# A change to a kernel

A Trainium2 kernel in Tile for eight cores. Each change is traced through the code before it is run; then its result is given, and at the end why.

## The inputs

From the reference program:

~~~python
D_MODEL = 2048
BATCH = 1
SEQ = 256
DEPTH = 1
CHUNK = 64
Q_BLOCK = 128
MIX_WIDTH = D_MODEL
MLA_HEADS = 8
MLA_Q_RANK = 512
MLA_KV_RANK = 256
MLA_NOPE_DIM = 128
MLA_ROPE_DIM = 64
MLA_V_DIM = 128
FOX_HEADS = 8
FOX_HEAD_DIM = 128
D_FF = 5632
MACARON_WEIGHT = 0.5
ROPE_THETA = 10000.0
EPS = 1e-6
N_MOD = 9
FOX_WIDTH = FOX_HEADS * FOX_HEAD_DIM
IN_SIZES = (MLA_Q_RANK, MLA_KV_RANK, MLA_ROPE_DIM, FOX_WIDTH, FOX_WIDTH, FOX_WIDTH, FOX_HEADS)
IN_WIDTH = sum(IN_SIZES)
IN_OFFSETS = tuple(int(v) for v in np.cumsum(IN_SIZES)[:-1])
kernel_name = "hybrid_mla_fox_macaron_adaln_block"
_drawn_inputs = setup_float32
def setup_float32(seed: int = 0) -> dict:
    key = jax.random.key(0)
    ks = jax.random.split(key, 32)
    f32 = jnp.float32
    L, D = DEPTH, D_MODEL
    def w(k, shape, fan_in, mult=1.0):
        return jax.random.normal(k, shape, f32) * (mult * fan_in ** -0.5)
    def gain(k, dim):
        return 1.0 + 0.05 * jax.random.normal(k, (L, dim), f32)
    return {
        "x": jax.random.normal(ks[0], (BATCH, SEQ, D), f32),
        "c": jax.random.normal(ks[1], (BATCH, D), f32),
        "w_ada": w(ks[2], (L, D, N_MOD * D), D, 0.5),
        "b_ada": 0.02 * jax.random.normal(ks[3], (L, N_MOD * D), f32),
        "g_ffn1_pre": gain(ks[4], D),
        "g_ffn1_post": gain(ks[5], D),
        "w1_gate": w(ks[6], (L, D, D_FF), D),
        "w1_up": w(ks[7], (L, D, D_FF), D),
        "w1_down": w(ks[8], (L, D_FF, D), D_FF),
        "g_mix_pre": gain(ks[9], D),
        "g_mix_post": gain(ks[10], D),
        "w_in": w(ks[11], (L, D, IN_WIDTH), D),
        "b_forget": jax.random.uniform(ks[12], (L, FOX_HEADS), f32, 1.0, 4.0),
        "g_q_a": gain(ks[13], MLA_Q_RANK),
        "w_uq": w(ks[14], (L, MLA_Q_RANK, MLA_HEADS * (MLA_NOPE_DIM + MLA_ROPE_DIM)), MLA_Q_RANK),
        "g_kv_a": gain(ks[15], MLA_KV_RANK),
        "w_ukv": w(ks[16], (L, MLA_KV_RANK, MLA_HEADS * (MLA_NOPE_DIM + MLA_V_DIM)), MLA_KV_RANK),
        "w_o": w(ks[17], (L, MIX_WIDTH, D), MIX_WIDTH),
        "g_ffn2_pre": gain(ks[18], D),
        "g_ffn2_post": gain(ks[19], D),
        "w2_gate": w(ks[20], (L, D, D_FF), D),
        "w2_up": w(ks[21], (L, D, D_FF), D),
        "w2_down": w(ks[22], (L, D_FF, D), D_FF),
    }
def setup_float32(seed=0):
    import zlib
    import numpy as np
    out = dict(_drawn_inputs(seed))
    spreads = {}
    factors = {'g_ffn1_pre': 5.306,
     'g_ffn1_post': 6.992,
     'g_mix_pre': 3.447,
     'g_mix_post': 3.882,
     'g_q_a': 8.0,
     'g_kv_a': 6.447,
     'g_ffn2_pre': 5.647,
     'g_ffn2_post': 8.0}
    for name, (base, spread) in spreads.items():
        noise = np.random.default_rng([zlib.crc32(name.encode()), seed]).standard_normal(out[name].shape)
        drawn = base * np.exp(spread * noise) if base else spread * noise
        out[name] = __import__('jax').numpy.asarray(drawn.astype(out[name].dtype))
    for name, factor in factors.items():
        out[name] = (out[name] * factor).astype(out[name].dtype)
    return out
def setup_inputs():
    return {k: jnp.asarray(v).astype(jnp.bfloat16) for k, v in setup_float32(0).items()}
~~~

## The kernel

This version passes the check below.

~~~python
import math
import numpy as np
import ml_dtypes
import concourse.bass as bass
from concourse import mybir
F32 = mybir.dt.float32
BF = mybir.dt.bfloat16
FH = mybir.dt.float16
AF = mybir.ActivationFunctionType
OP = mybir.AluOpType
AX = mybir.AxisListType
P = 128
D = 2048
KD = 16
NF = 6
EPS = 1e-6
WINDOW = 4
NEG = -1e30
def input_shard_spec():
    a = ("core_a", "core_b", "hbm")
    spec = {}
    for n in ("w1_gate", "w1_up", "w2_gate", "w2_up"):
        spec[n] = (None, None, a)
    for n in ("w1_down", "w2_down"):
        spec[n] = (None, a, None)
    return spec
def _consts():
    i = np.arange(P)
    ident = np.eye(P)
    chunk = np.where((i[None, :] // 64) <= (i[:, None] // 64), 0.0, NEG)
    causal = np.where(i[None, :] <= i[:, None], 0.0, NEG)
    cb = np.concatenate([ident, chunk, causal], axis=1).astype(ml_dtypes.bfloat16)
    s = -math.sqrt(128.0)
    tri = np.where(i[:, None] <= i[None, :], s, 0.0)
    u = np.concatenate([tri, np.full((P, P), s)], axis=1)
    half = 32
    inv = (np.float32(10000.0) ** (-np.arange(half, dtype=np.float32) / np.float32(half))).astype(np.float32)
    ang = np.arange(256, dtype=np.float32)[:, None] * inv[None, :]
    cos, sin = np.cos(ang).T, np.sin(ang).T
    c64 = np.concatenate([cos, cos], 0)
    s64 = np.concatenate([-sin, sin], 0)
    t2 = np.concatenate([c64, s64], 0)
    cf = t2.astype(np.float32)
    return cb, cf
def kernel(tc, ins, outs):
    nc = tc.nc
    out = outs[0]
    G = [list(range(8))]
    cbn, cfn = _consts()
    cb_d = nc.inline_tensor(cbn, name="cb")
    cf_d = nc.inline_tensor(cfn, name="cf")
    import contextlib
    with contextlib.ExitStack() as st:
        sb = st.enter_context(tc.sbuf_pool(name="sb", bufs=1))
        wk = st.enter_context(tc.sbuf_pool(name="wk", bufs=2))
        wad = st.enter_context(tc.sbuf_pool(name="wad", bufs=6))
        w1p = st.enter_context(tc.sbuf_pool(name="w1p", bufs=1))
        pg = st.enter_context(tc.psum_pool(name="pg", bufs=3))
        py = st.enter_context(tc.psum_pool(name="py", bufs=2))
        ps = st.enter_context(tc.psum_pool(name="ps", bufs=3))
        def T(shape, dt, name):
            return sb.tile(shape, dt, name=name, tag=name)
        def W(shape, dt, name):
            return wk.tile(shape, dt, name=name, tag=name)
        def V(shape, dt, name):
            return w1p.tile(shape, dt, name=name, tag=name)
        nc.scalar.preload_act_table_set("natural_log_exp_and_others")
        epst = T([P, 1], F32, "epst")
        nc.vector.memset(epst[:], EPS)
        def rsqrt(o, i, scale):
            nc.scalar.activation(o, i, AF.Ln, bias=epst[:], scale=scale)
            nc.scalar.activation(o, o, AF.Exp, scale=-0.5)
        def silu_mul(o, g, u, n):
            e = W([P, P], F32, "sg")
            nc.scalar.activation(e[0:n, :], g, AF.Exp, scale=-1.0)
            nc.scalar.activation(e[0:n, :], e[0:n, :], AF.Ln, bias=1.0)
            nc.scalar.activation(e[0:n, :], e[0:n, :], AF.Exp, scale=-1.0)
            nc.vector.tensor_mul(e[0:n, :], e[0:n, :], g)
            nc.vector.tensor_mul(o, e[0:n, :], u)
        st.enter_context(tc.manual_schedule(engines={mybir.EngineType.PE, mybir.EngineType.SP}))
        yrecv = [[T([P, 8, 256], FH, f"yrecv{i}{a}") for a in range(2)] for i in range(2)]
        hall = [[T([P, 8, 256], FH, f"hall{i}{a}") for a in range(2)] for i in range(2)]
        vsets = [[0, 1], [2, 4], [3], [5, 7], [6], [8]]
        modall = [T([P, 8, len(v) * 2], F32, f"modall{i}") for i, v in enumerate(vsets)]
        qall = [T([P, 4, 128], FH, f"qall{a}") for a in range(2)]
        kvall = [T([P, 2, 128], FH, f"kvall{a}") for a in range(2)]
        peall = [T([64, 128], FH, f"peall{a}") for a in range(2)]
        shared = [t[:] for l in (*yrecv, *hall) for t in l] + [t[:] for t in (*modall, *qall, *kvall, *peall)]
        nsem = 6 + 8 + 4 + 2
        ccst = st.enter_context(contextlib.ExitStack())
        cc = ccst.enter_context(tc.collective(replica_groups=G, shared_outs=shared, sems=nsem))
        semi = iter(cc.sems)
        def gather(dst, src, pattern):
            s = next(semi)
            i = cc.remote_dma_broadcast_einops(dst, src, remote_sem=s, repeat=pattern)
            cc.wait_inc(s, i, acquire=[dst])
        heavy = []
        gates = []
        def load(dst, src):
            i = nc.sync.dma_start(out=dst, in_=src)
            if len(heavy) >= WINDOW:
                tc.add_manual_dep(i.ins, heavy[-WINDOW].ins.name,
                                  mybir.DependencyInfo(mybir.DependencyClass.Sync, mybir.DependencyReason.DATA), reason="window")
            for gi in gates:
                tc.add_manual_dep(i.ins, gi.name, mybir.DependencyInfo(mybir.DependencyClass.Sync, mybir.DependencyReason.DATA), reason="gate")
            gates.clear()
            heavy.append(i)
            return i
        cb = T([P, 3 * P], BF, "cb")
        nc.scalar.dma_start(out=cb[:], in_=cb_d[:, :])
        ident = cb[:, 0:P]
        identh_t = T([P, P], FH, "identh")
        nc.vector.tensor_copy(out=identh_t[:], in_=ident)
        identh = identh_t[:]
        chunkm = cb[:, P:2 * P]
        causalm = cb[:, 2 * P:3 * P]
        onesb_t = T([P, P], BF, "onesb")
        nc.vector.memset(onesb_t[:], 1.0)
        onesb = onesb_t[:]
        o256 = T([P, P], BF, "o256")
        nc.vector.memset(o256[:], 1.0 / 256)
        o512 = T([P, P], BF, "o512")
        nc.vector.memset(o512[:], 1.0 / 512)
        onesf_t = T([P, P], F32, "onesf")
        nc.vector.memset(onesf_t[:], 1.0)
        onesf = onesf_t[:]
        par = T([112, P], BF, "par")
        names = ["g_ffn1_pre", "g_ffn1_post", "g_mix_pre", "g_mix_post", "g_ffn2_pre", "g_ffn2_post"]
        nc.scalar.dma_start(out=par[0:16, :], in_=ins["c"][0, :].rearrange("(k p) -> k p", p=P))
        bown = T([9, 2, P], BF, "bown")
        bv = ins["b_ada"][0, :].rearrange("(j x) -> j x", j=9)
        x_tok = [wk.tile([P, D], BF, name="xtok", tag="big4") for a in range(2)]
        for a in range(2):
            load(x_tok[a][:], ins["x"][0, a * P:(a + 1) * P, :])
        pid = nc.sync.partition_id()
        pidv = nc.vector.partition_id()
        for n, name in enumerate(names):
            nc.gpsimd.dma_start(out=par[16 + n * 16:32 + n * 16, :], in_=ins[name][0, :].rearrange("(k p) -> k p", p=P))
        def load_ada(j):
            tt = []
            for h in range(2):
                t = wad.tile([P, 8, 256], BF, name="wada", tag="wada")
                tt.append(t)
                for e in range(2):
                    r0 = h * 1024 + e * 512
                    src = ins["w_ada"][0, r0:r0 + 512, bass.ds(pid * 256 + j * D, 256)]
                    load(t[:, e * 4:(e + 1) * 4, :], src.rearrange("(k p) c -> p k c", p=P))
            return tt
        wa = {0: load_ada(0), 1: load_ada(1)}
        nc.sync.dma_start(out=bown[:].rearrange("j c p -> j (c p)"), in_=bv[:, bass.ds(pid * 256, 256)])
        wA = T([P, KD, 768], BF, "wA")
        wB = T([P, KD, 640], BF, "wB")
        wd = T([P, 6, D], BF, "wd")
        nc.gpsimd.memset(wd[64:128, 2, :], 0.0)
        hT = [T([P, 6, P], FH, f"hT{a}") for a in range(2)]
        for a in range(2):
            nc.gpsimd.memset(hT[a][64:128, 2, :], 0.0)
        def load_gu(pre, nm, c0, n, t, off, kp):
            src = ins[f"{pre}_{nm}"][0, :, c0:c0 + n].rearrange("(k p) c -> p k c", p=P)
            for k in range(0, KD, kp):
                load(t[:, k:k + kp, off:off + n], src[:, k:k + kp, :])
        def load_d(pre, g):
            c = slice(g * 512, (g + 1) * 512)
            src = ins[f"{pre}_down"]
            load(wd[:, 0:2, c], src[0, 0:256, c].rearrange("(f p) c -> p f c", p=P))
            load(wd[0:64, 2, c], src[0, 256:320, c])
            load(wd[:, 3:5, c], src[0, 320:576, c].rearrange("(f p) c -> p f c", p=P))
            load(wd[:, 5, c], src[0, 576:704, c])
        def load_ffn(pre, extra={}):
            parts = [("gate", 0, 320, wA, 0, 4), ("up", 0, 256, wB, 0, 4), ("up", 256, 448, wA, 320, 2), ("gate", 320, 384, wB, 256, 2)]
            for n, pt in enumerate(parts):
                load_gu(pre, *pt)
                if n in extra:
                    extra[n]()
            for g in range(4):
                load_d(pre, g)
        xo = T([32, D], BF, "xo")
        for a in range(2):
            nc.sync.dma_start(out=xo[a * 16:(a + 1) * 16, :], in_=ins["x"][0, bass.ds(pid * 16 + a * P, 16), :])
        cf = T([P, 2 * P], F32, "cf")
        nc.sync.dma_start(out=cf[:], in_=cf_d[:, :])
        load_ffn("w1")
        pT_ps = ps.tile([P, 112], BF, name="pT_ps", tag="ps")
        nc.tensor.transpose(pT_ps[:, 0:16], par[0:16, :], ident[0:16, 0:16])
        cond = T([P, 16], FH, "cond")
        ce = T([P, 16], F32, "ce")
        nc.scalar.activation(ce[:], pT_ps[:, 0:16], AF.Exp, scale=-1.0)
        nc.vector.tensor_scalar(out=ce[:], in0=ce[:], scalar1=1.0, scalar2=None, op0=OP.add)
        nc.vector.reciprocal(out=ce[:], in_=ce[:])
        nc.vector.tensor_mul(cond[:], ce[:], pT_ps[:, 0:16])
        pT2 = ps.tile([P, 112], BF, name="pT2", tag="ps")
        nc.tensor.transpose(pT2[:, :], par[:, :], ident[0:112, 0:112])
        gains = T([P, 6, 16], F32, "gains")
        nc.vector.tensor_copy(out=gains[:].rearrange("p a b -> p (a b)"), in_=pT2[:, 16:112])
        badaT = T([P, 9, 2], F32, "badaT")
        def load_bias():
            bT = ps.tile([P, 2, 10], BF, name="bT", tag="ps")
            for c in range(2):
                nc.tensor.transpose(bT[:, c, 0:9], bown[:, c, :], ident[0:9, 0:9])
            nc.vector.tensor_copy(out=badaT[:].rearrange("p j c -> p c j"), in_=bT[:, :, 0:9])
        rope2 = cf[:, :]
        modown = {}
        def modvec(j):
            i = [i for i, v in enumerate(vsets) if j in v][0]
            if i not in modown:
                modown[i] = W([P, 2 * len(vsets[i])], F32, f"modown{i}")
            n = vsets[i].index(j)
            pm = ps.tile([P, 2], F32, name="pm", tag="ps")
            for c in range(2):
                for k in range(KD):
                    nc.tensor.matmul(pm[:, c:c + 1], lhsT=wa[j][k // 8][:, k % 8, c * P:(c + 1) * P],
                                     rhs=cond[:, k:k + 1], start=(k == 0), stop=(k == KD - 1))
            if j == 0:
                load_bias()
            nc.vector.tensor_add(modown[i][:, 2 * n:2 * n + 2], pm[:], badaT[:, j, :])
        def modsend(i):
            gather(modall[i][:], modown[i][:], "R p f -> S p R f")
        def mods(i):
            for j in vsets[i]:
                modvec(j)
            modsend(i)
        def mvec(j):
            for i, vs in enumerate(vsets):
                if j in vs:
                    n = vs.index(j)
                    return modall[i][:, :, 2 * n:2 * n + 2]
        def gain(i):
            return gains[:, i, :].rearrange("p (r c) -> p r c", c=2)
        def make_B(j_sc, gi, name):
            t = T([P, 8, 2], F32, name)
            nc.vector.scalar_tensor_tensor(out=t[:], in0=mvec(j_sc), scalar=1.0, in1=gain(gi), op0=OP.add, op1=OP.mult)
            return t[:].rearrange("p r c -> p (r c)")
        def make_A(j, gi, wgt, name):
            t = T([P, 8, 2], F32, name)
            nc.vector.scalar_tensor_tensor(out=t[:], in0=mvec(j), scalar=float(wgt), in1=gain(gi), op0=OP.mult, op1=OP.mult)
            return t[:].rearrange("p r c -> p (r c)")
        def make_S(j, name):
            t = T([P, 8, 2], F32, name)
            nc.vector.tensor_copy(out=t[:], in_=mvec(j))
            return t[:].rearrange("p r c -> p (r c)")
        xnT = [T([P, KD, P], FH, f"xnT{a}") for a in range(2)]
        h1 = xnT
        dgs = []
        for a in range(2):
            ss = W([P, 1], F32, "ss")
            junk = xnT[a][:].rearrange("p k t -> p (k t)").bitcast(BF)
            nc.scalar.activation(junk, x_tok[a][:], AF.Square, accum_out=ss[:])
            rs = W([P, 1], F32, "rs")
            rsqrt(rs[:], ss[:], 1.0 / D)
            dg = W([P, P], FH, "dg")
            nc.vector.tensor_scalar(out=dg[:], in0=ident, scalar1=rs[:], scalar2=None, op0=OP.mult)
            dgs.append(dg)
        def xprep(a, g):
            tp = py.tile([P, 4, P], F32, name="tp", tag="yp")
            for kk in range(4):
                k = g * 4 + kk
                nc.tensor.matmul(tp[:, kk, :], lhsT=x_tok[a][:, k * P:(k + 1) * P], rhs=dgs[a][:], start=True, stop=True)
            if g % 2 == 0:
                nc.scalar.copy(out=xnT[a][:, g * 4:(g + 1) * 4, :], in_=tp[:])
            else:
                nc.vector.tensor_copy(out=xnT[a][:, g * 4:(g + 1) * 4, :], in_=tp[:])
        xT = [T([P, KD, 16], F32, f"xT{a}") for a in range(2)]
        xx = [T([P, 16], F32, f"xx{a}") for a in range(2)]
        def own_x():
            tpo = ps.tile([P, KD, 32], BF, name="tpo", tag="ps")
            for k in range(KD):
                nc.tensor.transpose(tpo[:, k, :], xo[:, k * P:(k + 1) * P], ident[0:32, 0:32])
            for a in range(2):
                nc.vector.tensor_copy(out=xT[a][:], in_=tpo[:, :, a * 16:(a + 1) * 16])
        def own_xx():
            for a in range(2):
                sq = w1p.tile([P, 1, KD, 16], BF, name="xsq", tag="s3")
                nc.scalar.activation(sq[:, 0, :, :], xT[a][:], AF.Square)
                pst = colsums(sq[:], 1)
                nc.vector.tensor_copy(out=xx[a][:], in_=pst[:, 0, :])
        def warm(n):
            t = py.tile([P, 4, P], F32, name="warm", tag="yp")
            for _ in range(n):
                nc.tensor.matmul(t[:].rearrange("p a b -> p (a b)"), lhsT=ident, rhs=x_tok[0][:, 0:512], start=True, stop=True)
        for g in range(4):
            xprep(0, g)
        modvec(0)
        xprep(1, 0)
        xprep(1, 1)
        modvec(1)
        modsend(0)
        xprep(1, 2)
        xprep(1, 3)
        own_x()
        warm(5)
        B1 = make_B(1, 0, "B1")
        S1 = make_S(0, "S1")
        for a in range(2):
            for k in range(KD):
                if k % 4 == 2:
                    nc.scalar.activation(h1[a][:, k, :], xnT[a][:, k, :], AF.Identity, bias=S1[:, k:k + 1], scale=B1[:, k:k + 1])
                else:
                    (nc.gpsimd if k % 4 == 3 else nc.vector).tensor_scalar(
                        out=h1[a][:, k, :], in0=xnT[a][:, k, :], scalar1=B1[:, k:k + 1], scalar2=S1[:, k:k + 1], op0=OP.mult, op1=OP.add)
        def gate_up(f, hk, a):
            t = pg.tile([P, 2, P], F32, name="gu", tag="gu")
            gu_mm(f, hk, t, 0)
            gu_mm(f, hk, t, 1)
            gu_act(f, a, t)
        def gate_up_split(f, hk, a):
            t = pg.tile([P, 2, P], F32, name="gu", tag="gu")
            gu_mm(f, hk, t, 0)
            def rest():
                gu_mm(f, hk, t, 1)
                gu_act(f, a, t)
            return rest
        def gate_up2(hkf):
            tt = [pg.tile([P, 4, P], F32, name="gu2", tag="gu") for _ in range(2)]
            for a in range(2):
                for f in range(2):
                    gu_mm(f, hkf(a), tt[f][:, 2 * a:2 * a + 2, :], 0)
            for f in range(2):
                for a in range(2):
                    gu_mm(f, hkf(a), tt[f][:, 2 * a:2 * a + 2, :], 1)
                for a in range(2):
                    gu_act(f, a, tt[f][:, 2 * a:2 * a + 2, :])
        def gu_mm(f, hk, t, w):
            def mm(u, lf):
                for k in range(KD):
                    nc.tensor.matmul(t[:, u, :], lhsT=lf(k), rhs=hk(k), start=(k == 0), stop=(k == KD - 1))
            if f < 2:
                if w == 0:
                    mm(0, lambda k: wA[:, k, f * P:(f + 1) * P])
                else:
                    mm(1, lambda k: wB[:, k, f * P:(f + 1) * P])
            elif f == 2:
                if w == 0:
                    mm(0, lambda k: wA[:, k, 256:384])
            elif w == 0:
                mm(1, lambda k: wA[:, k, f * P:(f + 1) * P])
            else:
                mm(0, lambda k: wB[:, k, (f - 1) * P:f * P])
        def gu_act(f, a, t):
            if f == 2:
                silu_mul(hT[a][0:64, f, :], t[0:64, 0, :], t[64:128, 0, :], 64)
            else:
                silu_mul(hT[a][:, f, :], t[:, 0, :], t[:, 1, :], P)
        def proj_out(i, a, terms, fill=None, evac=None):
            ysend = wk.tile([P, 8, KD, 16], FH, name="ysend", tag="big4")
            for g in range(4):
                t = py.tile([P, 4, P], F32, name="yp", tag="yp")
                for jj in range(4):
                    dk = g * 4 + jj
                    for n, (lf, rhs) in enumerate(terms):
                        nc.tensor.matmul(t[:, jj, :], lhsT=lf(dk), rhs=rhs, start=(n == 0), stop=(n == len(terms) - 1))
                src = t[:].rearrange("p k (s t) -> p k s t", s=8)
                dst = ysend[:, :, g * 4:(g + 1) * 4, :].rearrange("p s k t -> p k s t")
                (evac or (nc.scalar.copy if g % 2 == 0 else nc.vector.tensor_copy))(out=dst, in_=src)
                if g % 2 == 1:
                    h = g // 2
                    s = next(semi)
                    o = yrecv[i][a][:, :, h * 128:(h + 1) * 128]
                    inc = cc.remote_dma_broadcast_einops(o, ysend[:, :, h * 8:(h + 1) * 8, :].rearrange("p s k t -> p s (k t)"),
                                                         remote_sem=s, rearrange="R p S f -> S p R f")
                    cc.wait_inc(s, inc, acquire=[o])
                if fill:
                    fill(g)
            return yrecv[i][a]
        def go(g, n=1):
            for _ in range(n):
                next(g, None)
        def reduce(yr):
            yp = ps.tile([P, KD, 16], F32, name="ysum", tag="ps")
            for h in range(2):
                for r in range(8):
                    nc.tensor.matmul(yp[:, h * 8:(h + 1) * 8, :].rearrange("p k t -> p (k t)"), lhsT=identh,
                                     rhs=yr[:, r, h * 128:(h + 1) * 128], start=(r == 0), stop=(r == 7))
            return yp
        def bk(v):
            return v.unsqueeze(2).to_broadcast([P, KD, 16])
        def bt(v):
            return v.unsqueeze(1).to_broadcast([P, KD, 16])
        def colsums(sq, n):
            pst = ps.tile([P, n, 16], F32, name="pst", tag="ps")
            for k in range(KD):
                nc.tensor.matmul(pst[:], lhsT=onesb, rhs=sq[:, :, k, :], start=(k == 0), stop=(k == KD - 1))
            return pst
        def exchange(yr, a, A, B, S, i, after=None):
            x, x2 = xT[a], xx[a]
            y = reduce(yr)
            s3 = V([P, 3, KD, 16], BF, "s3")
            t = V([P, KD, 16], F32, "yA")
            nc.scalar.activation(s3[:, 0, :, :], y[:], AF.Square)
            nc.vector.tensor_mul(t[:], y[:], bk(A))
            nc.scalar.activation(s3[:, 2, :, :], t[:], AF.Square)
            nc.vector.tensor_mul(s3[:, 1, :, :], x[:], t[:])
            yield
            pst = colsums(s3, 3)
            xb = V([P, KD, 16], F32, "xb")
            nc.vector.tensor_mul(xb[:], x[:], bk(B))
            tb = V([P, KD, 16], F32, "tb")
            nc.vector.tensor_mul(tb[:], t[:], bk(B))
            r = W([P, 16], F32, "r")
            rsqrt(r[:], pst[:, 0, :], 1.0 / D)
            u = W([P, 16], F32, "u")
            nc.vector.tensor_mul(u[:], pst[:, 2, :], r[:])
            nc.vector.scalar_tensor_tensor(out=u[:], in0=pst[:, 1, :], scalar=2.0, in1=u[:], op0=OP.mult, op1=OP.add)
            nc.vector.tensor_mul(u[:], u[:], r[:])
            nc.vector.tensor_add(x2[:], u[:], x2[:])
            r2 = W([P, 16], F32, "r2")
            rsqrt(r2[:], x2[:], 1.0 / D)
            nc.vector.tensor_mul(tb[:], tb[:], bt(r[:]))
            nc.vector.tensor_add(xb[:], xb[:], tb[:])
            nc.vector.tensor_mul(xb[:], xb[:], bt(r2[:]))
            ho = W([P, KD, 16], FH, "ho")
            last = nc.vector.tensor_add(ho[:], xb[:], bk(S))
            gather(hall[i][a][:], ho[:].rearrange("p k t -> p (k t)"), "R p f -> S p R f")
            with tc.issue_after(last.ins):
                nc.vector.tensor_mul(t[:], t[:], bt(r[:]))
                nc.vector.tensor_add(x[:], x[:], t[:])
            if after:
                after(last.ins)
            yield
        def hk_of(i, a):
            v = hall[i][a][:].rearrange("p r (k t) -> p r k t", t=16)
            return lambda k: v[:, :, k, :]
        def down(i, a, fill=None, evac=None):
            return proj_out(i, a, [((lambda dk, f=f: wd[:, f, dk * P:(dk + 1) * P]), hT[a][:, f, :]) for f in range(6)], fill, evac)
        wi = T([P, KD, 512], BF, "wi")
        wf = T([P, KD, 8], BF, "wf")
        w_in = ins["w_in"]
        def ld_in(c0, off, n):
            src = w_in[0, :, off].rearrange("(k p) c -> p k c", p=P)
            kp = 4 if n == 128 else 8 if n == 64 else 16
            for k in range(0, KD, kp):
                load(wi[:, k:k + kp, c0:c0 + n], src[:, k:k + kp, :])
        def load_mixer():
            nc.gpsimd.memset(wi[:, :, 105:128], 0.0)
            ld_in(0, bass.ds(pid * 64, 64), 64)
            ld_in(64, bass.ds(pid * 32 + 512, 32), 32)
            ld_in(97, bass.ds(pid * 8 + 768, 8), 8)
            nc.sync.dma_start(out=wf[:], in_=w_in[0, :, 3904:3912].rearrange("(k p) c -> p k c", p=P))
            wraw = wad.tile([P, 8, 256], BF, name="wraw", tag="wada")
            v = ins["w_uq"][0].rearrange("(p j) c -> p j c", j=4)
            nc.sync.dma_start(out=wraw[:, 0:4, 0:192], in_=v[:, :, bass.ds(pid * 192, 192)])
            nc.sync.dma_start(out=wraw[:, 0:4, 192:224], in_=v[:, :, bass.ds(pid * 192 + 160, 32)])
            nc.sync.dma_start(out=wraw[:, 0:4, 224:256], in_=v[:, :, bass.ds(pid * 192 + 128, 32)])
            v = ins["w_ukv"][0].rearrange("(p j) c -> p j c", j=2)
            nc.sync.dma_start(out=wraw[:, 4:6, :], in_=v[:, :, bass.ds(pid * 256, 256)])
            wuq = T([P, 4, 256], FH, "wuq")
            wkv = T([P, 2, 256], FH, "wkv")
            gq = T([P, 4], BF, "gq")
            nc.sync.dma_start(out=gq[:], in_=ins["g_q_a"][0, :].rearrange("(p j) -> p j", j=4))
            gkv = T([P, 2], BF, "gkv")
            nc.sync.dma_start(out=gkv[:], in_=ins["g_kv_a"][0, :].rearrange("(p j) -> p j", j=2))
            bf_ = T([P, 2], BF, "bf_")
            nc.sync.dma_start(out=bf_[96:97, 0:1], in_=ins["b_forget"][0:1, bass.ds(pid, 1)])
            for n in (2, 0, 1):
                ld_in(128 + n * 128, bass.ds(pid * 128 + 832 + n * 1024, 128), 128)
            wo = T([P, 2, D], BF, "wo")
            def load_wo():
              for n in range(2):
                for c in range(0, D, 1024):
                    load(wo[:, n, c:c + 1024], ins["w_o"][0, bass.ds(pid * 128 + n * 1024, 128), c:c + 1024])
            gqf = T([P, 6], F32, "gqf")
            bsel = T([P, 1], F32, "bsel")
            def prep(after):
                with tc.issue_after(after):
                    nc.vector.tensor_copy(out=wi[:, :, 96:97], in_=wf[:, :, bass.ds(pidv, 1)])
                    nc.vector.tensor_copy(out=bsel[96:97, :], in_=bf_[96:97, 0:1])
                    nc.vector.tensor_copy(out=gqf[:, 0:4], in_=gq[:])
                    nc.vector.tensor_copy(out=gqf[:, 4:6], in_=gkv[:])
                    for j in range(4):
                        nc.vector.tensor_scalar(out=wuq[:, j, :], in0=wraw[:, j, :], scalar1=gqf[:, j:j + 1], scalar2=None, op0=OP.mult)
                    for j in range(2):
                        nc.vector.tensor_scalar(out=wkv[:, j, :], in0=wraw[:, 4 + j, :], scalar1=gqf[:, 4 + j:5 + j], scalar2=None, op0=OP.mult)
            return wuq, wkv, wo, bsel, prep, load_wo
        def h1k(a):
            return lambda k: h1[a][:, k, :]
        gate_up2(h1k)
        for j in (2, 4, 3):
            wa[j] = load_ada(j)
        wuq, wkv, wo, bsel, prep, load_wo = load_mixer()
        gate_up(2, h1k(0), 0)
        gate_up(2, h1k(1), 1)
        for f in (3, 4, 5):
            gate_up(f, h1k(0), 0)
        own_xx()
        gate_up(3, h1k(1), 1)
        yrA = down(0, 0)
        gate_up(4, h1k(1), 1)
        modvec(2)
        modvec(4)
        modsend(1)
        gate_up(5, h1k(1), 1)
        modvec(3)
        modsend(2)
        A1, B2, S2 = make_A(2, 1, 0.5, "A1"), make_B(4, 2, "B2"), make_S(3, "S2")
        exA = exchange(yrA, 0, A1, B2, S2, 0, prep)
        go(exA)
        yrB = down(0, 1, lambda g: go(exA) if g == 0 else None, evac=nc.scalar.copy)
        load_wo()
        exB = exchange(yrB, 1, A1, B2, S2, 0)
        for j in (5, 7):
            wa[j] = load_ada(j)
        load_ffn("w2", {0: lambda: wa.update({6: load_ada(6)}), 3: lambda: wa.update({8: load_ada(8)})})
        kfT, vf, kn, kr, vm, lgf, nrow = [], [], [], [], [], [], []
        SCM = 1.0 / math.sqrt(192.0)
        SCF = 1.0 / math.sqrt(128.0)
        def softmax_p(S, n, scale):
            w = n * P
            mx = W([P, 1], F32, "mx")
            nc.vector.reduce_max(out=mx[:], in_=S[:, 0:w], axis=AX.X)
            nm = W([P, 1], F32, "nm")
            nc.vector.tensor_scalar(out=nm[:], in0=mx[:], scalar1=-scale, scalar2=None, op0=OP.mult)
            pr = V([P, 256], F32, "pr")
            sm = W([P, 1], F32, "sm")
            nc.scalar.activation(pr[:, 0:w], S[:, 0:w], AF.Exp, bias=nm[:], scale=scale, accum_out=sm[:])
            rc = W([P, 1], F32, "rc")
            nc.vector.reciprocal(out=rc[:], in_=sm[:])
            pb = W([P, 256], FH, "pb")
            nc.vector.tensor_scalar(out=pb[:, 0:w], in0=pr[:, 0:w], scalar1=rc[:], scalar2=None, op0=OP.mult)
            return pb
        def attend(pb, n, vs):
            pt = ps.tile([P, 2, P], FH, name="pt", tag="ps")
            for b in range(n):
                nc.tensor.transpose(pt[:, b, :], pb[:, b * P:(b + 1) * P], identh)
            pT = V([P, 2, P], FH, "pT")
            nc.vector.tensor_copy(out=pT[:, 0:n, :], in_=pt[:, 0:n, :])
            po = ps.tile([P, P], F32, name="po", tag="ps")
            for b in range(n):
                nc.tensor.matmul(po[:], lhsT=vs[b], rhs=pT[:, b, :], start=(b == 0), stop=(b == n - 1))
            oT = W([P, P], FH, "oT")
            nc.scalar.copy(out=oT[:], in_=po[:])
            return oT
        def mixer_half(a):
            hk = hk_of(0, a)
            def projT(c0, n):
                t = pg.tile([P, 2, P], F32, name="gu", tag="gu")
                for k in range(KD):
                    nc.tensor.matmul(t[0:n, 0, :], lhsT=wi[:, k, c0:c0 + n], rhs=hk(k), start=(k == 0), stop=(k == KD - 1))
                return t
            t = projT(0, 128)
            lat = V([105, P], FH, "lat")
            nc.vector.tensor_copy(out=lat[:], in_=t[0:105, 0, :])
            f96 = slice(96, 97)
            z = V([P, P], F32, "z")
            nc.vector.tensor_scalar(out=z[f96, :], in0=t[f96, 0, :], scalar1=bsel[f96, :], scalar2=None, op0=OP.add)
            s = next(semi)
            inc = cc.remote_dma_broadcast_einops(qall[a][:], lat[0:64, :], remote_sem=s, repeat="R (i j) f -> S (R i) j f", sizes={"j": 4})
            inc += cc.remote_dma_broadcast_einops(kvall[a][:], lat[64:96, :], remote_sem=s, repeat="R (i j) f -> S (R i) j f", sizes={"j": 2})
            inc += cc.remote_dma_broadcast_einops(peall[a][:], lat[97:105, :], remote_sem=s, repeat="R p f -> S (R p) f")
            cc.wait_inc(s, inc, acquire=[qall[a][:], kvall[a][:], peall[a][:]])
            yield
            t = projT(384, 128)
            vT = V([P, P], FH, "vT")
            nc.vector.tensor_copy(out=vT[:], in_=t[:, 0, :])
            tv = ps.tile([P, P], FH, name="tv", tag="ps")
            nc.tensor.transpose(tv[:], vT[:], identh)
            v = T([P, P], FH, f"vf{a}")
            nc.vector.tensor_copy(out=v[:], in_=tv[:])
            vf.append(v)
            yield
            az = V([P, P], F32, "az")
            nc.scalar.activation(az[f96, :], z[f96, :], AF.Abs)
            nc.scalar.activation(az[f96, :], az[f96, :], AF.Exp, scale=-1.0)
            nc.scalar.activation(az[f96, :], az[f96, :], AF.Ln, bias=1.0)
            nc.vector.scalar_tensor_tensor(out=z[f96, :], in0=z[f96, :], scalar=0.0, in1=az[f96, :], op0=OP.min, op1=OP.subtract)
            nc.vector.tensor_scalar(out=z[f96, :], in0=z[f96, :], scalar1=-math.sqrt(128.0), scalar2=None, op0=OP.mult)
            ncum = T([P, P], F32, f"ncum{a}")
            nc.vector.tensor_tensor_scan(out=ncum[f96, :], data0=onesf[f96, :], data1=z[f96, :],
                                         initial=0.0 if a == 0 else nrow[0][f96, P - 1:P], op0=OP.mult, op1=OP.add)
            nrow.append(ncum)
            t = projT(128, 128)
            qf = V([P, P], FH, "qf")
            nc.scalar.copy(out=qf[:], in_=t[:, 0, :])
            yield
            sk = V([P, 2, P], BF, "lsq2")
            nc.scalar.activation(sk[:], kvall[a][:], AF.Square)
            sq = V([P, 4, P], BF, "lsq4")
            nc.vector.tensor_mul(sq[:], qall[a][:], qall[a][:])
            t = pg.tile([P, 2, P], F32, name="pkv", tag="gu")
            tq = pg.tile([P, 2, P], F32, name="pq", tag="gu")
            pst = ps.tile([P, 2 * P + 1], F32, name="plat", tag="ps")
            for j in range(2):
                nc.tensor.matmul(t[:, 0, :], lhsT=wkv[:, j, 0:P], rhs=kvall[a][:, j, :], start=(j == 0), stop=(j == 1))
            for j in range(2):
                nc.tensor.matmul(t[:, 1, :], lhsT=kvall[a][:, j, :], rhs=wkv[:, j, P:2 * P], start=(j == 0), stop=(j == 1))
            for j in range(2):
                nc.tensor.matmul(pst[:, 0:P], lhsT=o256[:], rhs=sk[:, j, :], start=(j == 0), stop=(j == 1))
            for j in range(2):
                nc.tensor.matmul(pst[:, 2 * P:2 * P + 1], lhsT=sk[:, j, :], rhs=o256[:, 0:1], start=(j == 0), stop=(j == 1))
            for j in range(4):
                nc.tensor.matmul(pst[:, P:2 * P], lhsT=o512[:], rhs=sq[:, j, :], start=(j == 0), stop=(j == 3))
            for u in range(2):
                for j in range(4):
                    nc.tensor.matmul(tq[:, u, :], lhsT=wuq[:, j, u * P:(u + 1) * P], rhs=qall[a][:, j, :], start=(j == 0), stop=(j == 3))
            r = V([P, 2 * P + 1], F32, "lr")
            rsqrt(r[:], pst[:], 1.0)
            rr = V([P, P], F32, "rr")
            nc.vector.tensor_mul(rr[:], rope2[:, a * P:(a + 1) * P], r[:, P:2 * P])
            k_ = T([P, P], FH, f"kn{a}")
            nc.vector.tensor_mul(k_[:], t[:, 0, :], r[:, 0:P])
            kn.append(k_)
            v_ = T([P, P], FH, f"vm{a}")
            nc.scalar.activation(v_[:], t[:, 1, :], AF.Copy, scale=r[:, 2 * P:2 * P + 1])
            vm.append(v_)
            qm = V([P, P], FH, "qm")
            nc.vector.tensor_mul(qm[:], tq[:, 0, :], r[:, P:2 * P])
            rt = V([P, P], F32, "rt")
            nc.vector.tensor_mul(rt[:], tq[:, 1, :], rr[:])
            qr = V([64, P], FH, "qr")
            nc.vector.tensor_add(qr[:], rt[0:64, :], rt[64:128, :])
            k1 = w1p.tile([64, P], F32, name="k1", tag="rr")
            nc.vector.tensor_mul(k1[:], peall[a][:], rope2[0:64, a * P:(a + 1) * P])
            k2 = w1p.tile([64, P], F32, name="k2", tag="az")
            for h in range(2):
                src = slice(32 - h * 32, 64 - h * 32)
                nc.vector.tensor_mul(k2[h * 32:h * 32 + 32, :], peall[a][src, :], rope2[64 + h * 32:96 + h * 32, a * P:(a + 1) * P])
            kr_ = T([64, P], FH, f"kr{a}")
            nc.vector.tensor_add(kr_[:], k1[:], k2[:])
            kr.append(kr_)
            yield
            t = projT(256, 128)
            kf = T([P, P], FH, f"kf{a}")
            nc.vector.tensor_copy(out=kf[:], in_=t[:, 0, :])
            kfT.append(kf)
            S = ps.tile([P, 256], F32, name="S", tag="ps")
            for b in range(a + 1):
                o = S[:, b * P:(b + 1) * P]
                nc.tensor.matmul(o, lhsT=qf[:], rhs=kfT[b][:], start=True, stop=False)
                if b == a:
                    nc.tensor.matmul(o, lhsT=ident, rhs=causalm, start=False, stop=False)
                nc.tensor.matmul(o, lhsT=onesf[f96, :], rhs=nrow[b][f96, :], start=False, stop=True)
            pbF = softmax_p(S, a + 1, SCF)
            yield
            S = ps.tile([P, 256], F32, name="S", tag="ps")
            for b in range(a + 1):
                o = S[:, b * P:(b + 1) * P]
                nc.tensor.matmul(o, lhsT=qm[:], rhs=kn[b][:], start=True, stop=False)
                if b == a:
                    nc.tensor.matmul(o, lhsT=ident, rhs=chunkm, start=False, stop=False)
                nc.tensor.matmul(o, lhsT=qr[:], rhs=kr[b][:], start=False, stop=True)
            pbM = softmax_p(S, a + 1, SCM)
            yield
            oF = attend(pbF, a + 1, [t[:] for t in vf])
            yield
            oM = attend(pbM, a + 1, [t[:] for t in vm])
            yield
            yr2[a] = proj_out(1, a, [((lambda dk: wo[:, 0, dk * P:(dk + 1) * P]), oM[:]),
                                     ((lambda dk: wo[:, 1, dk * P:(dk + 1) * P]), oF[:])])
            yield
        yr2 = [None, None]
        mA, mB = mixer_half(0), mixer_half(1)
        go(mA, 3)
        go(mA)
        go(exB)
        go(mA, 2)
        go(exB)
        warm(4)
        go(mA, 3)
        modvec(5)
        modvec(7)
        modsend(3)
        go(mB)
        modvec(6)
        modsend(4)
        A2, B3, S3 = make_A(5, 3, 1.0, "A2"), make_B(7, 4, "B3"), make_S(6, "S3")
        go(mB, 2)
        ex2A = exchange(yr2[0], 0, A2, B3, S3, 1)
        go(ex2A)
        go(ex2A)
        go(mB, 2)
        warm(4)
        gate_up(0, hk_of(1, 0), 0)
        go(mB)
        gate_up(1, hk_of(1, 0), 0)
        go(mB, 3)
        ex2B = exchange(yr2[1], 1, A2, B3, S3, 1)
        gate_up(2, hk_of(1, 0), 0)
        gate_up(3, hk_of(1, 0), 0)
        go(ex2B)
        mods(5)
        go(ex2B)
        A3 = make_A(8, 5, 0.5, "A3")
        ccst.close()
        yrecv.append([sb.tile([P, 8, 256], FH, name=f"yr2{a}", tag=f"yrecv0{a}") for a in range(2)])
        fin = sb.tile([P, 2, D], BF, name="fin", tag="wi")
        cc = ccst.enter_context(tc.collective(replica_groups=G, shared_outs=[fin[:]] + [t[:] for t in yrecv[2]], sems=6))
        semi = iter(cc.sems)
        def final(yr, a):
            ys = reduce(yr)
            sq = V([P, 3, KD, 16], BF, "s3")
            nc.scalar.activation(sq[:, 0, :, :], ys[:], AF.Square)
            yA = V([P, KD, 16], F32, "yA")
            nc.vector.tensor_mul(yA[:], ys[:], bk(A3))
            pst = colsums(sq[:, 0:1], 1)
            r = W([P, 16], F32, "r")
            rsqrt(r[:], pst[:, 0, :], 1.0 / D)
            yield
            nc.vector.tensor_mul(yA[:], yA[:], bt(r[:]))
            xf = W([P, KD, 16], BF, "xf")
            nc.vector.tensor_add(xf[:], yA[:], xT[a][:])
            ob = sb.tile([16, KD, P], BF, name="ob", tag="xo")
            for g in range(2):
                tp = ps.tile([16, 8, P], BF, name="tpf", tag="ps")
                for kk in range(8):
                    nc.tensor.transpose(tp[:, kk, :], xf[:, g * 8 + kk, :], ident)
                if g == 0:
                    nc.scalar.copy(out=ob[:, 0:8, :], in_=tp[:])
                else:
                    nc.vector.tensor_copy(out=ob[:, 8:16, :], in_=tp[:])
            gather(fin[:, a, :], ob[:].rearrange("t k p -> t (k p)"), "R t f -> S (R t) f")
            nc.sync.dma_start(out=out[0, a * P:(a + 1) * P, :], in_=fin[:, a, :])
            yield
        gate_up(4, hk_of(1, 0), 0)
        gate_up(5, hk_of(1, 0), 0)
        fin_B0 = gate_up_split(0, hk_of(1, 1), 1)
        yr = down(2, 0)
        fin_B0()
        gate_up(1, hk_of(1, 1), 1)
        gate_up(2, hk_of(1, 1), 1)
        fA = final(yr, 0)
        go(fA)
        gate_up(3, hk_of(1, 1), 1)
        go(fA)
        for f in (4, 5):
            gate_up(f, hk_of(1, 1), 1)
        fB = final(down(2, 1), 1)
        go(fB, 2)
~~~

## The check

Each version is built for the chip and then run in the instruction-level simulator with its race detector on. The run must end, and the outputs must be finite and agree with the reference within bounds. A version can fail by a data race, a semaphore race, a deadlock, NaN or inf, wrong values, a read of memory that it has not written, or a refusal by the build. The simulator fills memory that was never written with NaN and refuses most reads of bytes that still belong to an earlier tile. Tile gives a tile its slot at its first write; tiles of one tag take their slots in the order in which the code first writes them, while other ready work may be reordered; a deadlock over slots is found when the kernel is built.

## Change 1, to the kernel above

~~~diff
--- before.py
+++ after.py
@@ -496,9 +496,9 @@
         yrB = down(0, 1, lambda g: go(exA) if g == 0 else None, evac=nc.scalar.copy)
         load_wo()
         exB = exchange(yrB, 1, A1, B2, S2, 0)
-        for j in (5, 7):
+        for j in (5, 7, 6):
             wa[j] = load_ada(j)
-        load_ffn("w2", {0: lambda: wa.update({6: load_ada(6)}), 3: lambda: wa.update({8: load_ada(8)})})
+        load_ffn("w2", {3: lambda: wa.update({8: load_ada(8)})})
         kfT, vf, kn, kr, vm, lgf, nrow = [], [], [], [], [], [], []
         SCM = 1.0 / math.sqrt(192.0)
         SCF = 1.0 / math.sqrt(128.0)
@@ -657,15 +657,14 @@
         modvec(5)
         modvec(7)
         modsend(3)
-        go(mB)
+        go(mB, 2)
+        A2, B3, S3 = make_A(5, 3, 1.0, "A2"), make_B(7, 4, "B3"), make_S(6, "S3")
+        ex2A = exchange(yr2[0], 0, A2, B3, S3, 1)
+        go(ex2A)
         modvec(6)
         modsend(4)
-        A2, B3, S3 = make_A(5, 3, 1.0, "A2"), make_B(7, 4, "B3"), make_S(6, "S3")
-        go(mB, 2)
-        ex2A = exchange(yr2[0], 0, A2, B3, S3, 1)
         go(ex2A)
-        go(ex2A)
-        go(mB, 2)
+        go(mB, 3)
         warm(4)
         gate_up(0, hk_of(1, 0), 0)
         go(mB)
~~~

### Trace

1. The hunks.
 - Hunk 1: `for j in (5, 7, 6)` loads `wa[6]` right after `wa[7]`, and `extra[0]` of `load_ffn("w2", ...)` goes. This touches tag `wada` (6 slots) and the SP queue.
 - Hunk 2a: `go(mB)` becomes `go(mB, 2)`. `A2, B3, S3`, `exchange` and the first `go(ex2A)` move ahead of `modvec(6)` and `modsend(4)`. This touches `modall[3]`, `modall[4]`, `modown[4]`, `S3`, and tags `ps`, `s3`, `yA`.
 - Hunk 2b: the second `go(ex2A)` follows `modsend(4)`, then `go(mB, 3)`.

2. Hunk 1, slots of `wada` in first-write order: wa0 takes 0,1; wa1 2,3; wa2 4,5; wa4 0,1; wa3 2,3; wraw 4; wa5 5,0; wa7 1,2; wa6 3,4; wa8 5,0. Can SP block in a cycle? wa5 needs `modvec(2)` and `modvec(4)`. wa7 needs `modvec(4)` and `modvec(3)`. wa6 needs `modvec(3)` and the readers of `wraw` in `prep`. On PE those modvecs stand before `down(0, 1, ...)`, and `prep` is traced in the second `go(exA)`, inside that call's `fill(0)`. The `wo` loads that the mixer needs stand before wa5. wa8 needs `modvec(5)`, whose weights were loaded earlier. No cycle.

3. Hunk 1, names: `modvec(6)` reads `wa[6]`, now set by the loop. In `load_ffn`, `if n in extra` skips 0 and still runs 3. The loads and the `heavy` window run in the same SP order that `load` records, each new edge pointing back to an earlier load. Closed.

4. Generator counts. `mB` was advanced 1+2+2+1+3 = 9 times and is now advanced 2+3+1+3 = 9. `ex2A` is advanced twice in both. `yr2[0]` is set when `mA` reaches its eighth stage: 3+1+2+3 = 9 advances precede it. `exchange(yr2[0], ...)` therefore receives a real buffer.

5. Semaphores. Sends go through `next(semi)`: `modsend(3)`, then the first stage of `mB`, then `modsend(4)`, then the second stage of `ex2A`. No send is added, so the total against `nsem = 6 + 8 + 4 + 2 = 20` is unchanged, and every core runs the same code. Each `s` has one group of increments and one `wait_inc`. Closed.

6. Stage 1 of `ex2A`, then `modvec(6)`. Stage 1 takes `ysum` from `ps`, plus `s3` and `yA`. `pm` takes another of the three `ps` slots, and its reader is `tensor_add` into `modown[4]`. Readers of `ysum` are the Square and the `tensor_mul`, which wait on `yr2[0]` and `A2`. `A2` comes from `mvec(5)` in `modall[3]`, whose send is `modsend(3)`, still ahead. `B3` uses `mvec(7)`, also in `modall[3]`. No cycle and no missing writer for these two.

7. `S3`: `make_S(6, "S3")` runs `nc.vector.tensor_copy(out=t[:], in_=mvec(j))`. With `vsets = [[0, 1], [2, 4], [3], [5, 7], [6], [8]]`, 6 sits alone at index 4, so `mvec(6)` is `modall[4][:, :, 0:2]`, 16 fp32 per partition. Who writes those bytes before this read? The only writer is `gather(modall[i][:], modown[i][:], ...)` with i = 4, called by `modsend(4)`. Its `cc.wait_inc(s, i, acquire=[dst])` is what hands the bytes to later readers.

8. In the changed text `modsend(4)` stands after `make_S` and after the first `go(ex2A)`. `modsend(0)` to `modsend(3)` fill the other modall tiles. `modall[4]` has its own name and tag in `sb`, and listing it in `shared_outs` writes no values. Could scheduling save it by moving the copy later? Dependencies follow the traced order: the copy is a read before the write, so the edge is write-after-read, and the local acquire comes after the copy. Nothing makes the copy wait for the gather. The suspicion stands: all 128 partitions of `S3` are copied from bytes never written.

9. Consequence. `S3` enters at `nc.vector.tensor_add(ho[:], xb[:], bk(S))` in the second stage of both exchanges, so unwritten contents would reach `hall[1]`, every FFN2 input and the output. Nothing recomputes `S3` after `modsend(4)`.

10. Could a race come first? The remote writes of `modall[4]` by peers are ordered against a local read only by whatever readiness the collective signals; its internals are not printed, so that stays possible and not certain. The source of a peer's send is its own `modvec(6)`, which PE issues after the reduce of `ex2A`; the copy depends on none of that and is ready far earlier. The bad read is met on every schedule that keeps the traced order.

11. Weighing. Hunk 1 and the moved `mB` stages close. The certain fault is the read of `modall[4]` ahead of its only writer. NaN in `ho` would be its sequel, and a race with the peers' late writes is a weaker second. The forecast is a refused read of never-written memory at the `S3` copy.

Verdict before the run: it reads memory that it has not written, or goes out of bounds (chance of passing: 3 in 100).

### Result

The version read memory that it had not written, or went out of bounds.

~~~text
concourse.bass_interp.WorkerFailure: Worker process crashed during simulation: 1 (exit code 1), 2 (exit code 1), 3 (exit code 1), 4 (exit code 1), 5 (exit code 1), 6 (exit code 1), 7 (exit code 1), 8 (exit code 1)
Worker 1 raised RuntimeError: Attempt to read data for sbuf tensor modall4_132 (id: 19) accessed memory that's uninitialized
(The other workers' errors are in this exception's `raised`, and on stderr.)
~~~

## Trying a fix

Steps 7 and 8 found it. The message's `modall4_132` is `modall[4]`, named by worker 1; all eight exit with code 1. `make_S(6, "S3")` reads that tile before `modsend(4)`. The repair defers only this copy, since `exchange` needs `S3` only in its second stage.

~~~diff
--- before.py
+++ after.py
@@ -659,9 +659,12 @@
         modsend(3)
         go(mB, 2)
-        A2, B3, S3 = make_A(5, 3, 1.0, "A2"), make_B(7, 4, "B3"), make_S(6, "S3")
+        A2, B3 = make_A(5, 3, 1.0, "A2"), make_B(7, 4, "B3")
+        S3t = T([P, 8, 2], F32, "S3")
+        S3 = S3t[:].rearrange("p r c -> p (r c)")
         ex2A = exchange(yr2[0], 0, A2, B3, S3, 1)
         go(ex2A)
         modvec(6)
         modsend(4)
+        nc.vector.tensor_copy(out=S3t[:], in_=mvec(6))
         go(ex2A)
         go(mB, 3)
~~~

The copy into `S3t` now follows the gather that acquires `modall[4]`, and both second stages read `S3` after it. Stage one never touches `S`, and a tile gets its slot at its first write, so the early view is harmless. Tile count, space and the order of sends stay as in the failing version. The remaining risk is a fault hidden behind the first crash, in the moved `ps` order or the `wada` loads; both appear closed. Chance of passing: 91 in 100.

The patched version passed the check.

The run confirms that the patch cures the fault: the copy of `mvec(6)` now follows the acquire made through `modsend(4)`, and the unwritten read is gone. It gives up no part of the change: the early first stage, the moved `mB` stages and the load order all stay. No run tested hunk 1 or the stage moves alone, and the patched version was not run on a chip. The printed code shows no second `mvec` read ahead of its send.

## Why change 1 failed

`cc.wait_inc(s, i, acquire=[dst])`, in its default form used here, executes nothing: this core's later reads and writes of `dst` wait for the count. A read traced before that declaration does not wait for that count.

In the kernel before the change `modsend(4)` preceded `make_S`, which put the copy behind the acquire.

A chip would be harmed (not run): `S3` would be taken from whatever SBUF held, is never recomputed, and is added into `ho`.

The trace in hindsight. Steps 7 and 8 decided it, and the run's message bears them out.

Step 4 is false in "`yr2[0]` is set when `mA` reaches its eighth stage". `mixer_half` yields eight times before `yr2[a] = proj_out(...)`, so the ninth advance sets it. The 3+1+2+3 = 9 advances are still exactly enough.

Step 8 is false in "`modsend(0)` to `modsend(3)` fill the other modall tiles": `modall[5]` is filled by `modsend(5)`, which `mods(5)` calls later. That does not touch the finding, since `modall[4]` still has `modsend(4)` as its only writer.

The slot list in step 2, the 9 against 9 advances of `mB` and the 20 semaphores recount correctly. The patched version keeps that load order and those stage moves, and it passed, so those doubts are settled for the check in this combination. The possible race with peers' late writes (step 10) was not reported in the printed message; in the patched version the copy follows the acquire, so that version lacks it.

To carry over. When a consumer's first stage is moved ahead of a gather, check each operand built for its later stages: any read that needs the gathered values, such as a copy, must be traced after the `wait_inc` that acquires the buffer, even if its result is used only later.
